# A change to a kernel

A Trainium2 kernel in raw Bass. Each change is traced through the code before it is run; then its result is given, and at the end why.

## The inputs

From the reference program:

~~~python
D_MODEL = 1024
BATCH = 1
SEQ = 512
DEPTH = 1
POOL_WIDTH = D_MODEL // 2
POOL_WINDOWS = (2, 4, 8, 16)
N_POOL_GROUPS = len(POOL_WINDOWS)
POOL_GROUP = POOL_WIDTH // N_POOL_GROUPS
HEAD_DIM = 64
N_HEADS = (D_MODEL // 2) // HEAD_DIM
N_KV = 2
HEADS_PER_KV = N_HEADS // N_KV
Q_WIDTH = N_HEADS * HEAD_DIM
KV_WIDTH = N_KV * HEAD_DIM
CMP_STRIDE = 16
CMP_BLOCK = 2 * CMP_STRIDE
CMP_HIDDEN = 4 * HEAD_DIM
SLC_BLOCK = 64
N_SELECT = 16
WINDOW = 512
Q_BLOCK = SLC_BLOCK
ALIBI_MAX = 8.0
MIX_SIZES = (POOL_WIDTH, Q_WIDTH, KV_WIDTH, KV_WIDTH, KV_WIDTH, KV_WIDTH, KV_WIDTH, KV_WIDTH, 3 * N_HEADS, 2 * D_MODEL)
MIX_IN = sum(MIX_SIZES)
V_SLOTS = (3, 5, 7)
D_FF = 2816
ALPHA = (2.0 * DEPTH) ** 0.25
BETA = (8.0 * DEPTH) ** -0.25
LN_EPS = 1e-5
NEG = -1e30
FORCE = 1e9
kernel_name = 'hybrid_pool_nsa_macaron_block'
~~~

The reference program's inputs, by name, type and shape:

~~~text
x: float32 [1, 512, 1024]
c: float32 [1, 1024]
ln_in_g: float32 [1024]
ln_in_b: float32 [1024]
w_ada: float32 [1, 1024, 9216]
b_ada: float32 [1, 9216]
ffn1_w_in: float32 [1, 1024, 5632]
ffn1_w_out: float32 [1, 2816, 1024]
ln1_g: float32 [1, 1024]
ln1_b: float32 [1, 1024]
w_mix_in: float32 [1, 1024, 3864]
pool_w: float32 [1, 4, 128, 128]
pool_scale: float32 [1, 512]
cmp_pos_k: float32 [1, 32, 64]
cmp_k_w1: float32 [1, 2048, 256]
cmp_k_w2: float32 [1, 256, 64]
cmp_pos_v: float32 [1, 32, 64]
cmp_v_w1: float32 [1, 2048, 256]
cmp_v_w2: float32 [1, 256, 64]
w_branch_a: float32 [1, 512, 1024]
w_branch_b: float32 [1, 512, 1024]
w_mix_out: float32 [1, 1024, 1024]
ln2_g: float32 [1, 1024]
ln2_b: float32 [1, 1024]
ffn2_w_in: float32 [1, 1024, 5632]
ffn2_w_out: float32 [1, 2816, 1024]
ln3_g: float32 [1, 1024]
ln3_b: float32 [1, 1024]
~~~

## The kernel

This version passes the check below. Parts that the changes do not touch are left out, as marked.

~~~python
import math
from contextlib import ExitStack
import numpy as np
import concourse.bass as bass
from concourse import mybir
F32 = mybir.dt.float32
F32R = mybir.dt.float32r
ALU = mybir.AluOpType
ACT = mybir.ActivationFunctionType
AX = mybir.AxisListType
P = 128
D = 1024
T = 512
KT = D // P
TT = T // P
F = 2816
FT = F // P
HEADS, HEAD = 8, 64
# ... lines 19 to 21 left out
N_CMP = T // STRIDE - 1
# ... lines 23 to 27 left out
NEG = -1e30
# ... lines 29 to 32 left out
IN_PANELS = 2 * FT
# ... lines 34 to 44 left out
C_BADA, C_LNG, C_LNB, C_PSCALE, C_C = 0, 72, 104, 136, 140
N_COLS = 148
LNS = 4
P_OFF = [0, 128, 384, 768]
P_LEN = 1280
PAIR_UNITS = [(j, br) for j in range(HPG) for br in range(2)]
NPU = len(PAIR_UNITS)
TURNS = [(0, (0, 1)), (1, (0, 1)), (2, (0,)), (2, (1,)), (3, (0,)), (3, (1,))]
TURN_BANK = [4, 5, 7]
PT_T = 3 * P
# ... lines 55 to 64 stand in the diff
O_X = SBUF_BASE
O_HHI = O_X + 4 * KT * T
O_HLO = O_HHI + 4 * KT * T
O_RAW = O_HLO + 4 * KT * T
O_WHI = O_RAW + 2 * 4096
O_WLO = O_WHI + 4 * 4096
O_ADARAW = O_WLO + 4 * 4096
O_ACC = O_ADARAW + 3 * 2048
O_SCR = O_ACC + 3 * 4096
O_REGION = O_SCR + 4 * 2048
O_CONST = O_REGION + 2 * FT * 4 * T
def need(eng, sem, value):
    if not isinstance(value, int) or value > 0:
        eng.wait_ge(sem, value)
def build(nc, xT, cols, ada_w, ada1, ffn_in, ffn_out, mix_w, pool_w, branch_w, mixout_w,
          w1, w2, pos, ident_in, dist_in, cbias_in, cmask_in, icnt_in, out):
    with ExitStack() as ctx:
        def at(name, shape, offset, dt=F32):
            return nc.alloc_sbuf_tensor_at(name, shape, dt, offset=offset)
        ctx.enter_context(nc.sbuf_tensor("whole", [P, 53200], F32))
        X = at("X", [P, KT, T], O_X)
        h_hi = at("h_hi", [P, KT, T], O_HHI, F32R)
# ... lines 87 to 89 left out
        w_lo = at("w_lo", [P, 4, 1024], O_WLO, F32R)
        ada_raw = at("ada_raw", [P, 3, 512], O_ADARAW)
        acc = at("acc", [P, 3, 1024], O_ACC)
        scr = at("scr", [P, 4, T], O_SCR)
        hbuf = at("hbuf", [P, KT, T], O_REGION + 20480)
        act_hi = at("act_hi", [P, FT, T], O_REGION, F32R)
        act_lo = at("act_lo", [P, FT, T], O_REGION + FT * 2048, F32R)
        ada_first = [at(f"ada_first{k}", [P, KT, 2 * P], O_REGION + (8192 * k if k < 2 else 20480 + 8192 * k))
# ... lines 98 to 104 stand in the diff
        qT = at("qT", [P, 4, T], R)
        kT = at("kT", [P, 2, T], R + 8192)
        V = at("V", [P, 2, TT, P], R + 12288)
        vT = at("vT", [P, 2, T], R + 16384)
        w1v = at("w1v", [P, PAIRS, 256], R)
        blocks = at("blocks", [P, 4, PAIRS // 2, 64], R + 20480)
        PT = at("PT", [P, 2, 2, PT_LEN], O_ADARAW)
        Pr = at("Pr", [P, 2, 2, P_LEN], R + 20480)
        pads = at("pads", [P, 4, 528], R + 30720)
        hidden = at("hidden", [P, 4, 64], R + 39168)
        cbias = at("cbias", [P, TT, HEADS, N_CMP], R + 40960)
        PcT = at("PcT", [P, GROUPS, T], R + 40960)
        dist = at("dist", [P, T], R + 45056)
        abias = [at("abias0", [P, 2, T], R + 47104), at("abias1", [P, 2, T], R + 16384)]
        Pc = at("Pc", [P, TT, HEADS, CPAD], R + 51200)
        cmask = at("cmask", [P, TT, CPAD], R + 55296)
        G = at("G", [P, TT, 24], R + 55808)
        nmax = at("nmax", [P, 64], R + 56192)
        psumv = at("psumv", [P, 64], R + 56448)
        pscl = at("pscl", [P, 64], R + 56704)
        cst = at("cst", [P, 3, 32], R + 56960)
        pool_hi = at("pool_hi", [P, 4, T], R + 57344, F32R)
        pool_lo = at("pool_lo", [P, 4, T], R + 65536, F32R)
        o_hi = at("o_hi", [P, 4, T], R + 73728, F32R)
        o_lo = at("o_lo", [P, 4, T], R + 81920, F32R)
        w1k = at("w1k", [P, PAIRS, 256], R + 73728)
        mixed_hi = at("mixed_hi", [P, KT, T], R, F32R)
        mixed_lo = at("mixed_lo", [P, KT, T], R + 16384, F32R)
        tab = at("tab", [P, 2, 2, T], R + 32768)
# ... lines 134 to 139 left out
        mod = at("mod", [P, 6, 8], o + 2432)
# ... lines 141 to 145 left out
        st = at("st", [P, 8, TT], o + 4352)
        colp = at("colp", [P, 24], o + 4480)
        assert o + 4576 <= 229344
        psum = ctx.enter_context(nc.psum_tensor("psum", [P, 8, T], F32))
        def bank(n, w=T):
            return psum[:, n, 0:w]
        def sem(name):
            return ctx.enter_context(nc.semaphore(name))
# ... lines 154 to 177 left out
        stats_small = sem("stats_small")
        rows_made = sem("rows_made")
        rows_ready = sem("rows_ready")
        rows_copied = sem("rows_copied")
# ... lines 182 to 188 left out
        first_cols = sem("first_cols")
        first_mod = sem("first_mod")
# ... lines 191 to 197 left out
        scaled = sem("scaled")
        xhat_done = sem("xhat_done")
        h_made = sem("h_made")
        h_hi_done = sem("h_hi_done")
# ... lines 202 to 206 left out
        hidden_made = sem("hidden_made")
# ... lines 208 to 254 left out
        N_ADA = {1: 6, "mix": 6, 2: 2}
        ADA_CHUNK = {1: 2, "mix": 5, 2: 8}
        ADA_SLOT = {1: [0, 0, 0], "mix": [16, 16, 16], 2: [32, 32, 32]}
        def ada_slot_count(phase, step, q):
            per = 2 if N_ADA[phase] == 6 else 1
# ... lines 260 to 265 left out
        def _(sp):
# ... lines 267 to 269 left out
            def ada_unit(phase, step, q):
                u = ADA_BASE[phase] + N_ADA[phase] * step + q
                need(sp, ada_used, u - (2 if N_ADA[phase] == 6 else 1))
                col = (ADA_CHUNK[phase] + q // 2) * 1024 + (q % 2) * 512
                sp.dma_start(ada_raw[:, q % 3, :], ada_w[step, :, col:col + 512]).then_inc(
                    ada_landed[q % 3], 16)
            def feed_forward(n):
                base = in_base(n)
                def step(it, with_ada, with_panels=True):
                    for j in range(4):
# ... lines 280 to 282 left out
                        if with_ada:
                            per = N_ADA[n]
# ... lines 285 to 304 left out
            for i in range(4):
                sp.dma_start(X[:, 2 * i:2 * i + 2, :], xT[:, 2 * i:2 * i + 2, :]).then_inc(
# ... lines 307 to 338 left out
            for i, m in enumerate(LAST_ORDER):
                sp.wait_ge(x_scaled, 8 * 3 + i + 1)
                sp.dma_start(out[m, :, :], X[:, m, :]).then_inc(out_stored, 16)
            sp.wait_ge(out_stored, 16 * KT)
        @block.gpsimd
        def _(gp):
            gp.memset(ones[:, :], 1.0).then_inc(memset_done, 1)
            gp.memset(cpad[:, :, :], 0.0).then_inc(memset_done, 1)
            def split(p, slot):
                gp.wait_ge(split_hi, p + 1)
                gp.tensor_tensor(w_lo[:, slot, :], raw[:, slot % 2, :], w_hi[:, slot, :].bitcast(F32),
                                 ALU.subtract).then_inc(split_done, 1)
# ... lines 351 to 378 left out
            for L, end in ((1, B_MIX), (2, B_FFN2)):
# ... lines 380 to 397 left out
                for m in range(KT):
                    gp.wait_ge(h_hi_done, 8 * L + m + 1)
                    gp.tensor_tensor(h_lo[:, m, :], hbuf[:, m, :], h_hi[:, m, :].bitcast(F32),
                                     ALU.subtract).then_inc(h_split, 1)
            splits(start, N_PANELS)
            gp.wait_ge(z_done, 8 * 3)
            for m in range(POOL_NORM, KT):
                gp.wait_ge(rows_copied, 2 * 1 + 1)
                gp.tensor_tensor(X[:, m, :], X[:, m, :], scr[:, 2, :], ALU.mult).then_inc(pool_scaled, 1)
                gp.wait_ge(rows_copied, 2 * 1 + 2)
                gp.wait_ge(pool_scaled, m - POOL_NORM + 1)
                gp.tensor_tensor(X[:, m, :], X[:, m, :], scr[:, 3, :], ALU.subtract).then_inc(xhat_pool, 1)
        @block.tensor
        def _(pe):
# ... lines 412 to 416 left out
            def panel_over_h(p, wslot, b, h_wait=None):
                pe.wait_ge(split_done, p + 1)
                for k in range(KT):
                    if h_wait is not None:
                        pe.wait_ge(h_split, h_wait + k + 1)
                    ins = product(bank(b), wslot, k, h_hi[:, k, :], h_lo[:, k, :], k == 0, k == KT - 1)
                ins.then_inc(panels_used, 1)
            def turn_modulation(s, b, taken):
                need(pe, ada_taken, taken)
                for m in range(8):
                    ins = pe.transpose(psum[:, b + m // 4, (m % 4) * P:(m % 4) * P + P],
# ... lines 428 to 449 stand in the diff
                for m in range(KT):
                    if m % 2 == 0:
                        pe.wait_ge(x_landed[m // 2], 16)
                    q = 32 * (m % 2)
                    pe.matmul(psum[q:q + 32, 0, :], ones[:, 0:32], X[:, m, :], start=(m < 2), stop=(m >= 6))
                    pe.wait_ge(x_squared if m % 2 else sq_done, m // 2 + 1)
# ... lines 456 to 461 stand in the diff
                    ins = pe.matmul(psum[:, 1, 2 * t:2 * t + 2], sqsum[:, t * P:(t + 1) * P], pick[:, :],
                                    start=True, stop=True)
                ins.then_inc(x_stats, 1)
# ... lines 465 to 471 stand in the diff
                for i, added in enumerate((s_added, q_added)):
                    pe.wait_ge(added, 7 * L)
                    for t in range(TT):
                        ins = pe.transpose(psum[:, 6 + i, t * P:(t + 1) * P],
                                           scr[:, i, t * P:(t + 1) * P], ident[:, :])
                    ins.then_inc(stats_ready, 1)
                for i in range(2):
                    pe.wait_ge(rows_made, 2 * L - 1 + i)
# ... lines 480 to 488 stand in the diff
                for i in range(FIRST * KT):
                    k, m = divmod(i, FIRST)
                    if m == 0:
                        if n == 1 and k + AHEAD < KT:
                            first_modulation_rows(k + AHEAD)
# ... lines 494 to 506 stand in the diff
                pe.wait_ge(ada_used, ADA_BASE[n] + 8 * N_ADA[n])
                zb = 0 if n == 1 else 16
                ada0 = 0 if n == 1 else 6
                def out_tiles(it):
                    for m4 in range(4):
                        m = 4 * it + m4
                        if it == 0 and m4 < N_ADA[n] // 2:
                            turn_modulation(m4, 6, ada0 + m4)
                        if not isinstance(it, int) or m >= 2:
                            pe.wait_ge(z_done, zb + m - 1)
                        k = 0
                        for j, kn in enumerate(OUT_SPLIT):
                            i = 3 * m4 + j
                            pe.wait_ge(split_done, ob + 12 * it + i + 1)
                            if it == 0 and m4 == 0:
                                pe.wait_ge(act_split, cb + k + kn)
                            for kk in range(kn):
                                ins = product(bank(4 + m4 % 2), i % 4, kk, act_hi[:, k, :],
                                              act_lo[:, k, :], k == 0, k == FT - 1)
                                k += 1
                            ins.then_inc(panels_used, 1)
                out_tiles(0)
                out_tiles(1)
                pe.wait_ge(ada_taken, ada0 + N_ADA[n] // 2)
                norm_stats(1 if n == 1 else 3)
# ... lines 532 to 543 stand in the diff
                n = MIX8.index(name)
                b = n % 2
                if n in (2, 3):
                    pe.wait_ge(kv_blocks, 4 * (n - 1))
                if n > 3:
                    pe.wait_ge(act_evac, n - 3)
                p = pidx[name]
                panel_over_h(p, p % 4, b, h_wait)
            k8_panel("kc", 8)
# ... lines 553 to 556 left out
            for kv in range(2):
                for i in range(PAIRS):
                    half = i // 8
                    ins = pe.matmul(psum[0:CROWS, 2, 256 * kv:256 * kv + 256],
# ... lines 561 to 565 left out
            for n in range(4):
                ins = pe.transpose(psum[:, 3, 64 * n:64 * n + CROWS], scr[0:CROWS, 0, P * n:P * n + P],
# ... lines 568 to 733 left out
            pe.wait_ge(ada_used, ADA_BASE["mix"] + 8 * N_ADA["mix"])
            for m in range(KT):
# ... lines 736 to 741 left out
                for k in range(KT):
                    if m == 0:
                        pe.wait_ge(br_split, k + 1)
                    ins = product(bank(m % 2), p % 4, k, mixed_hi[:, k, :], mixed_lo[:, k, :],
# ... lines 746 to 751 left out
        def _(act):
            chain = [0]
            def link(ins):
                chain[0] += 1
                ins.then_inc(act_chain, 1)
                act.wait_ge(act_chain, chain[0])
            def split(p, slot, filled):
                act.wait_ge(raw_landed[slot % 2], 16 * filled)
                need(act, panels_used, p - 3)
                act.activation(w_hi[:, slot, :], raw[:, slot % 2, :], ACT.Copy).then_inc(split_hi, 1)
            todo = [0]
            def split_before(used):
                while todo[0] < min(used + 3, N_PANELS):
                    p = todo[0]
                    split(p, p % 4, p // 2 + 1)
                    todo[0] += 1
            def wait_used(used):
                split_before(used)
                act.wait_ge(panels_used, used)
            def square(L, m):
                act.wait_ge(z_done, 8 * (L - 1) + m + 1)
                if m >= 2:
                    act.wait_ge(q_added, 7 * (L - 1) + max(m - 2, 1))
# ... lines 775 to 797 stand in the diff
                    def make_h(m):
                        act.wait_ge(xhat_done, 8 * L + m + 1)
                        if L == 0:
                            act.wait_ge(first_mod, m + 1)
# ... lines 802 to 812 stand in the diff
                                first_row(m + AHEAD)
                            for p in FIRST_SPLITS[m]:
                                split(p, p % 4, p // 2 + 1)
                                todo[0] += 1
                            if m + 1 < KT:
                                make_h(m + 1)
                                make_hi(m + 1)
                        else:
                            if m and m + 1 < KT:
                                make_h(m + 1)
                            make_hi(m)
                            if m == 0:
                                make_h(1)
                if L == 0:
                    act.wait_ge(mod_ready, 1)
                for m in range(KT) if L < 3 else LAST_ORDER:
                    if L == 3 and m >= POOL_NORM:
                        act.wait_ge(xhat_pool, m - POOL_NORM + 1)
                    else:
                        act.wait_ge(xhat_done, 8 * L + m + 1)
                    act.activation(X[:, m, :], X[:, m, :], ACT.Identity,
                                   bias=mod[:, 3, m:m + 1], scale=mod[:, 2, m:m + 1]).then_inc(x_scaled, 1)
            def feed_forward(n):
                base, cb = in_base(n), chunk_base(n)
                def chunk(it, c2, b=None):
                    c = 2 * it + c2
                    if not (isinstance(c, int) and c == 0):
                        act.wait_ge(hidden_made, cb + c)
                        act.activation(act_hi[:, c - 1, :] if isinstance(c, int) else
                                       act_hi[:, bass.ds(c - 1, 1), :].rearrange("p o t -> p (o t)"),
                                       scr[:, 1 - c2, :], ACT.Copy).then_inc(act_hi_done, 1)
                    if b is None:
                        split(base + 2 * c + 3, (2 * c2 + 3) % 4, base // 2 + c + 2)
                        act.wait_ge(panels_used, base + 2 * c + 1)
                    need(act, act_split, cb + c - 1)
                    act.activation(scr[:, c2, :], bank(2 * c2 if b is None else b), ACT.Tanh,
                                   scale=0.5).then_inc(tanh_done, 1)
                    if b is None:
                        split(base + 2 * c + 4, 2 * c2, base // 2 + c + 3)
# ... lines 852 to 866 left out
                act.wait_ge(hidden_made, cb + FT)
                act.activation(act_hi[:, FT - 1, :], scr[:, (FT - 1) % 2, :], ACT.Copy).then_inc(act_hi_done, 1)
# ... lines 869 to 874 left out
            act.activation(cact[:, :], colv[:, C_C:C_C + 8], ACT.Tanh, scale=0.5).then_inc(c_tanh, 1)
            for m in range(0, KT, 2):
                act.wait_ge(x_landed[m // 2], 16)
                act.activation(hbuf[:, m, :], X[:, m, :], ACT.Square).then_inc(sq_done, 1)
# ... lines 879 to 893 left out
            def taken(name):
# ... lines 895 to 897 left out
            for g in range(4):
                wait_used(taken(f"u{g}"))
# ... lines 900 to 903 left out
                act.activation(pads[:, g % 2, 16:528], bank(k8_bank(f"u{g}")), ACT.Copy).then_inc(act_evac, 1)
                if g >= 1:
                    act.wait_ge(pool_delta, g + 1)
                    act.activation(pool_hi[:, g - 1, :], pads[:, 2 + (g - 1) % 2, 16:528],
                                   ACT.Copy).then_inc(pool_hi_done, 1)
            act.wait_ge(pool_delta, 5)
            act.activation(pool_hi[:, 3, :], pads[:, 3, 16:528], ACT.Copy).then_inc(pool_hi_done, 1)
# ... lines 911 to 915 left out
            act.activation(sq, sq, ACT.Tanh, scale=GELU_A).then_inc(cmp_tanh, 1)
            wait_used(taken("gate"))
            act.activation(vT[:, 0, :], bank(k8_bank("gate")), ACT.Tanh, scale=0.5).then_inc(act_evac, 1)
            wait_used(taken("q0"))
            act.activation(qT[:, 0, :], bank(k8_bank("q0")), ACT.Copy, scale=HEAD ** -0.5).then_inc(act_evac, 1)
            for j in range(1, 4):
                wait_used(taken(f"q{j}"))
                act.activation(qT[:, j, :], bank(k8_bank(f"q{j}")), ACT.Copy, scale=HEAD ** -0.5).then_inc(act_evac, 1)
            act.wait_ge(cmp_shifted, 1)
            act.activation(Pc[:, :, :, 0:N_CMP], Pc[:, :, :, 0:N_CMP], ACT.Exp).then_inc(cmp_exp, 1)
            for br, name in enumerate(("kslc", "kwin")):
                wait_used(taken(name))
                act.activation(kT[:, br, :], bank(k8_bank(name)), ACT.Copy).then_inc(act_evac, 1)
# ... lines 929 to 935 left out
            def take_turned(u, i):
# ... lines 937 to 943 left out
                act.activation(dst, src, ACT.Copy).then_inc(turned_act, 1)
            def take_heads(j):
                act.wait_ge(o_made, 2 * j + 2)
                act.activation(o_hi[:, j, :], bank(O_BANK), ACT.Copy).then_inc(o_hi_done, 1)
            for t in range(TT):
                exps(0, t)
            for v, name in enumerate(("vslc", "vwin")):
                wait_used(taken(name))
                act.activation(vT[:, v, :], bank(k8_bank(name)), ACT.Copy).then_inc(act_evac, 1)
            for g in range(4):
                act.wait_ge(pool_mixed, g + 1) if g < 3 else act.wait_ge(panels_used, taken("poolw"))
                act.activation(pool_hi[:, g, :], bank(4 + g), ACT.Copy,
                               scale=colv[:, C_PSCALE + g:C_PSCALE + g + 1]).then_inc(poolout_hi, 1)
# ... lines 957 to 971 left out
            for m in range(KT):
                b = 4 * (m % 2)
                for q in range(2):
# ... lines 975 to 977 left out
                    act.activation(tab[:, m % 2, q, :], bank(b + q), ACT.Tanh, scale=0.5).then_inc(br_tanh, 1)
# ... lines 979 to 981 left out
                act.activation(mixed_hi[:, m, :], tab[:, m % 2, 0, :], ACT.Copy).then_inc(br_hi, 1)
# ... lines 983 to 994 left out
        def _(dve):
            chain = [0]
            def link(ins):
                chain[0] += 1
                ins.then_inc(dve_chain, 1)
                dve.wait_ge(dve_chain, chain[0])
            def sums(L, m):
# ... lines 1002 to 1007 left out
                dve.tensor_tensor(scr[:, 0, :], a, X[:, m, :], ALU.add).then_inc(s_added, 1)
            def squares(L, m):
# ... lines 1010 to 1014 left out
                a = scr[:, 2, :] if m == 1 else scr[:, 1, :]
                dve.tensor_tensor(scr[:, 1, :], a, scr[:, 2 + m % 2, :], ALU.add).then_inc(q_added, 1)
            def modulation(b, chunk):
                for i in range(2):
                    ins = dve.tensor_reduce(colp[:, 4 * i:4 * i + 4],
                                            bank(b + i).rearrange("p (m c) -> p m c", c=P), AX.X, ALU.add)
                link(ins)
                dve.tensor_tensor(ada[:, 8 * chunk:8 * chunk + 8], colp[:, 0:8],
                                  colv[:, C_BADA + 8 * chunk:C_BADA + 8 * chunk + 8],
                                  ALU.add).then_inc(ada_taken, 1)
            def norm_columns(L):
                g = colv[:, C_LNG + 8 * L:C_LNG + 8 * L + 8]
                b = colv[:, C_LNB + 8 * L:C_LNB + 8 * L + 8]
                if L < 3:
                    sh = ada[:, 24 * L:24 * L + 8]
                    sc = ada[:, 24 * L + 8:24 * L + 16]
                    link(dve.tensor_scalar(mod[:, 5, :], sc, 1.0, None, ALU.add))
                    dve.tensor_tensor(mod[:, 0, :], mod[:, 5, :], g, ALU.mult)
                    link(dve.tensor_tensor(mod[:, 1, :], mod[:, 5, :], b, ALU.mult))
                    dve.tensor_scalar(mod[:, 2, :], g, ALPHA, None, ALU.mult)
                    dve.tensor_scalar(mod[:, 3, :], b, ALPHA, None, ALU.mult)
                    dve.tensor_tensor(mod[:, 1, :], mod[:, 1, :], sh, ALU.add).then_inc(mod_ready, 1)
                else:
                    dve.tensor_scalar(mod[:, 2, :], g, 1.0, None, ALU.mult)
                    dve.tensor_scalar(mod[:, 3, :], b, 1.0, None, ALU.mult).then_inc(mod_ready, 1)
# ... lines 1040 to 1047 stand in the diff
                    for i in range(2):
                        dve.wait_ge(stats_ready, 2 * L - 1 + i)
                        ins = dve.tensor_reduce(st[:, 6 * i, :], bank(6 + i).rearrange("p (t c) -> p t c", c=P),
                                                AX.X, ALU.add)
                        if i == 0:
                            link(ins)
                            ins = dve.tensor_scalar(st[:, 0, :], st[:, 0, :], 1.0 / D, None, ALU.mult)
                        link(ins)
                    link(dve.tensor_tensor(st[:, 2, :], st[:, 0, :], st[:, 0, :], ALU.mult))
                    link(dve.scalar_tensor_tensor(st[:, 3, :], st[:, 6, :], 1.0 / D, st[:, 2, :], ALU.mult, ALU.subtract))
                dve.tensor_scalar(st[:, 3, :], st[:, 3, :], 0.0, EPS, ALU.max, ALU.add).then_inc(var_done, 1)
                dve.wait_ge(std_done, L + 1)
                link(dve.reciprocal(st[:, 5, :], st[:, 4, :]))
                link(dve.tensor_tensor(st[:, 6, :], st[:, 5, :], st[:, 5, :], ALU.mult))
# ... lines 1062 to 1070 stand in the diff
                                      ident[:, :].rearrange("p (o c) -> p o c", o=1).broadcast_to([P, TT, P]),
                                      st[:, row, :].rearrange("p (t o) -> p t o", o=1).broadcast_to([P, TT, P]),
                                      ALU.mult).then_inc(rows_made, 1)
            def normalize_tile(L, m):
                if m < (POOL_NORM if L == 3 else KT):
                    if L in (1, 2):
                        dve.wait_ge(rows_ready, 2 * L + 1)
                    else:
                        dve.wait_ge(rows_copied, 2 * (L // 3) + 1)
                    dve.tensor_tensor(X[:, m, :], X[:, m, :], bank(6) if L in (1, 2) else scr[:, 2, :],
                                      ALU.mult).then_inc(scaled, 1)
                if m >= 1:
                    if L in (1, 2):
                        dve.wait_ge(rows_ready, 2 * L + 2)
                    else:
                        dve.wait_ge(rows_copied, 2 * (L // 3) + 2)
                    dve.wait_ge(scaled, 8 * L + m)
                    dve.tensor_tensor(X[:, m - 1, :], X[:, m - 1, :], bank(7) if L in (1, 2) else scr[:, 3, :],
                                      ALU.subtract).then_inc(xhat_done, 1)
# ... lines 1090 to 1092 left out
            def ada_unit(phase, step, q):
                u = ADA_BASE[phase] + N_ADA[phase] * step + q
                dve.wait_ge(ada_landed[q % 3], 16 * ada_slot_count(phase, step, q))
                a = acc[:, q // 2, (q % 2) * 512:(q % 2) * 512 + 512]
                if isinstance(step, int):
                    sc = cact[:, step:step + 1]
                else:
                    sc = cact[:, bass.ds(step, 1)]
                if isinstance(step, int) and step == 0:
                    dve.tensor_scalar(a, ada_raw[:, q % 3, :], sc, None, ALU.mult).then_inc(ada_used, 1)
                else:
                    dve.wait_ge(ada_used, u - N_ADA[phase] + 1)
                    dve.scalar_tensor_tensor(a, ada_raw[:, q % 3, :], sc, a, ALU.mult, ALU.add).then_inc(ada_used, 1)
            def feed_forward(n):
                base, cb = in_base(n), chunk_base(n)
                def lo(c, b):
                    dve.wait_ge(act_hi_done, cb + c + 1)
                    if isinstance(c, int):
                        hi, lo_ = act_hi[:, c, :], act_lo[:, c, :]
                    else:
                        hi = act_hi[:, bass.ds(c, 1), :].rearrange("p o t -> p (o t)")
                        lo_ = act_lo[:, bass.ds(c, 1), :].rearrange("p o t -> p (o t)")
                    dve.tensor_tensor(lo_, scr[:, b, :], hi.bitcast(F32), ALU.subtract).then_inc(act_split, 1)
                def chunk(it, c2, with_ada, b=None):
                    c = 2 * it + c2
                    if not (isinstance(c, int) and c == 0):
                        lo(c - 1, 1 - c2)
                    dve.wait_ge(tanh_done, cb + c + 1)
# ... lines 1121 to 1133 stand in the diff
                    chunk(c // 2, c % 2, c >= 2, 2 * c)
                with dve.Fori(2, KT) as it:
                    chunk(it, 0, True)
                    chunk(it, 1, True)
                with dve.Fori(KT, FT // 2) as it:
                    chunk(it, 0, False)
                    chunk(it, 1, False)
                lo(FT - 1, (FT - 1) % 2)
            def residual(L, gate_chunk, factor, used):
# ... lines 1143 to 1145 left out
                for m in range(KT):
# ... lines 1147 to 1151 left out
                    if m == 0:
                        dve.wait_ge(ada_taken, cols0 + 1)
                        link(dve.tensor_scalar(mod[:, 4, :], ada[:, 8 * gate_chunk:8 * gate_chunk + 8], factor,
# ... lines 1155 to 1161 left out
                    dve.scalar_tensor_tensor(X[:, m, :], bank(y_bank + m % 2), mod[:, 4, m:m + 1], X[:, m, :],
                                             ALU.mult, ALU.add).then_inc(z_done, 1)
# ... lines 1164 to 1170 left out
            link(dve.scalar_tensor_tensor(cact[:, :], cact[:, :], 1.0, colv[:, C_C:C_C + 8], ALU.add, ALU.mult))
            link(dve.tensor_scalar(cact[:, :], cact[:, :], 0.5, None, ALU.mult))
            dve.wait_ge(memset_done, 2)
            dve.tensor_copy(cpad[:, :, 0:1], cact[:, :].rearrange("p (r o) -> p r o", o=1)).then_inc(cpad_made, 1)
            g0, b0 = colv[:, C_LNG:C_LNG + 8], colv[:, C_LNB:C_LNB + 8]
            link(dve.tensor_scalar(first_b[:, :], colv[:, C_BADA + 8:C_BADA + 16], 1.0, None, ALU.add))
            dve.tensor_scalar(mod[:, 2, :], g0, ALPHA, None, ALU.mult)
            dve.tensor_scalar(mod[:, 3, :], b0, ALPHA, None, ALU.mult).then_inc(mod_ready, 1)
            for m in range(1, KT, 2):
                dve.wait_ge(x_landed[m // 2], 16)
                dve.tensor_tensor(hbuf[:, m, :], X[:, m, :], X[:, m, :], ALU.mult).then_inc(x_squared, 1)
            dve.wait_ge(x_summed, 1)
# ... lines 1183 to 1189 stand in the diff
                                         ALU.add, ALU.mult)
                dve.scalar_tensor_tensor(mod[:, 1, k:k + 1], shift_, colv[:, C_BADA + k:C_BADA + k + 1],
                                         mod[:, 5, k:k + 1], ALU.add, ALU.add).then_inc(first_mod, 1)
            def first_low(k):
                dve.wait_ge(h_hi_done, k + 1)
# ... lines 1195 to 1217 stand in the diff
            norm(1)
            norm_tiles(1)
            def taken(name):
                return B_MIX + MIX.index(name) + 1
            dve.wait_ge(h_split, 16)
            for i in range(4):
                ins = dve.memset(pads[:, i, 0:16], 0.0)
            ins.then_inc(pool_delta, 1)
            dve.memset(Pc[:, :, :, N_CMP:CPAD], 0.0)
            for kv, name in enumerate(("kc", "vc")):
                dve.wait_ge(panels_used, taken(name))
                for half in range(2):
                    for r in range(2):
                        for g in range(GROUPS):
                            src = psum[64 * g:64 * g + 64, kv, r:T:2].rearrange("p (n i) -> p i n", i=8)
                            dst = blocks[64 * r:64 * r + 64, 2 * kv + half, :, 32 * g:32 * g + 32]
                            pp = posv[64 * r:64 * r + 64, kv:kv + 1, 8 * half:8 * half + 8]\
                                .rearrange("p o i -> p i o").broadcast_to([64, 8, 32])
                            ins = dve.tensor_tensor(dst, src, pp, ALU.add)
                            if r == 1:
                                ins.then_inc(kv_blocks, 1)
            for g, w in enumerate(WINDOWS):
# ... lines 1240 to 1244 left out
                link(dve.tensor_tensor(s[:, 1:528], u[:, 1:528], u[:, 0:527], ALU.add))
                step = 2
                cur, oth = s, scr[:, 2:4, :].rearrange("p a t -> p (a t)")
# ... lines 1248 to 1256 left out
                dve.tensor_tensor(s[:, 16:32], head, u[:, 16:32], ALU.subtract).then_inc(pool_delta, 1)
                if g >= 1:
                    dve.wait_ge(pool_hi_done, g)
                    dve.tensor_tensor(pool_lo[:, g - 1, :], pads[:, 2 + (g - 1) % 2, 16:528],
                                      pool_hi[:, g - 1, :].bitcast(F32), ALU.subtract).then_inc(pool_split, 1)
            dve.wait_ge(pool_hi_done, 4)
            dve.tensor_tensor(pool_lo[:, 3, :], pads[:, 3, 16:528],
                              pool_hi[:, 3, :].bitcast(F32), ALU.subtract).then_inc(pool_split, 1)
# ... lines 1265 to 1271 left out
            dve.scalar_tensor_tensor(scr[0:CROWS, 0, :], sq, 1.0, hb, ALU.add, ALU.mult).then_inc(cmp_act, 1)
# ... lines 1273 to 1285 left out
            dve.tensor_scalar(G[:, :, :], gt, 0.5, 0.5, ALU.mult, ALU.add).then_inc(gates_taken, 1)
# ... lines 1287 to 1352 left out
            def take_heads(j):
                dve.wait_ge(o_hi_done, j + 1)
                dve.tensor_tensor(o_lo[:, j, :], bank(O_BANK), o_hi[:, j, :].bitcast(F32),
                                  ALU.subtract).then_inc(o_split, 1)
# ... lines 1357 to 1360 left out
            for v in range(2):
                dve.wait_ge(v_turned, v + 1)
                dve.tensor_copy(V[:, v, :, :].rearrange("p t c -> p (t c)"), bank(2 + v)).then_inc(v_taken, 1)
            for g in range(4):
                dve.wait_ge(poolout_hi, g + 1)
                dve.scalar_tensor_tensor(pool_lo[:, g, :], bank(4 + g), colv[:, C_PSCALE + g:C_PSCALE + g + 1],
                                         pool_hi[:, g, :].bitcast(F32), ALU.mult, ALU.subtract).then_inc(poolout_split, 1)
            for g in range(GROUPS):
                dve.wait_ge(cmp_PT, g + 1)
                dve.tensor_copy(PcT[:, g, :], bank(4 + g)).then_inc(cmp_PT_taken, 1)
# ... lines 1371 to 1389 left out
            def mixed_lo_part(m):
                dve.wait_ge(br_hi, m + 1)
                dve.tensor_tensor(mixed_lo[:, m, :], tab[:, m % 2, 0, :], mixed_hi[:, m, :].bitcast(F32),
                                  ALU.subtract).then_inc(br_split, 1)
            for m in range(KT):
# ... lines 1395 to 1398 left out
                for q in range(2):
                    dve.wait_ge(br_tanh, 2 * m + q + 1)
                    dve.scalar_tensor_tensor(tab[:, m % 2, q, :], tab[:, m % 2, q, :], 1.0, bank(b + 2 + q),
                                             ALU.add, ALU.mult).then_inc(br_gated, 1)
                dve.wait_ge(br_gated, 2 * m + 2)
                dve.tensor_tensor(tab[:, m % 2, 0, :], tab[:, m % 2, 0, :], tab[:, m % 2, 1, :],
                                  ALU.add).then_inc(br_mixed, 1)
# ... lines 1406 to 1417 left out
def _constants():
# ... lines 1419 to 1425 left out
    cb = np.where(d[:, None, :] < 0, NEG, -slopes[None, :, None] * d[:, None, :]).astype(np.float32)
    cb = cb.reshape(TT, P, HEADS, N_CMP).transpose(1, 0, 2, 3)
# ... lines 1428 to 1436 left out
    at = {f"u{g}": np.arange(P) + P * g for g in range(4)}
# ... lines 1438 to 1440 left out
        at[n] = np.arange(P) + kv0 + P * i
# ... lines 1442 to 1480 left out
    ins = {}
    for name in arrays:
        arrays[name] = np.ascontiguousarray(arrays[name])
        ins[name] = nc.dram_tensor(f"in_{name}", arrays[name].shape, F32, kind="ExternalInput").ap()
# ... lines 1485 to 1490 left out
~~~

## The check

Each version is built for the chip and then run in the instruction-level simulator with its race detector on. The run must end, and the outputs must be finite and agree with the reference within bounds. A version can fail by a data race, a semaphore race, a deadlock, NaN or inf, wrong values, a read of memory that it has not written, or a refusal by the build. The simulator fills memory that was never written with NaN and refuses most reads of bytes that still belong to an earlier tile. The race detector takes semaphore waits and drains, with what follows from them, as order. Queue order serves between TensorE's matmuls and transposes, except in the row-tile case below; on another engine it does not order a compute instruction's write after an earlier compute instruction's read, whatever the distance. It also counts as data races, when nothing orders them, two engines on one PSUM bank and 32-partition quadrant, reads included; two matmuls from different row tiles of one tiling mode into one bank and quadrant; and two Pool instructions in which different Q7 cores both read or both write the same 16 partitions, the cores being counted from each operand's start partition. A wait on an engine's compute instruction covers its earlier compute instructions. Most reads of SBUF or PSUM bytes last written under another tensor's name are refused, padding included.

## Change 1, to the kernel above

~~~diff
--- before.py
+++ after.py
@@ -55,10 +55,11 @@
 PT_LEN = 13 * P
 O_BANK = 6
 FIRST = 6
-FIRST_LOADS = [("a", 0), ("p", 0), ("a", 1), ("p", 1), ("a", 2), ("p", 2), ("a", 3), ("a", 4), ("p", 3), ("a", 5),
-               ("a", 6), ("a", 7), ("p", 4), ("p", 5), ("p", 6)]
+FIRST_LOADS = [("p", 0), ("a", 0), ("a", 1), ("a", 2), ("a", 3), ("p", 1), ("a", 4), ("a", 5), ("p", 2), ("a", 6),
+               ("a", 7), ("p", 3), ("p", 4), ("p", 5), ("p", 6)]
 FIRST_SPLITS = [[2], [3], [4], [5], [], [6], [], []]
-AHEAD = 2
+AHEAD = 4
+FIRST_BANK = [6, 7, 4, 5, 6, 7, 6, 7]
 POOL_NORM = 5
 LAST_ORDER = [0, 1, 5, 2, 3, 6, 4, 7]
 SBUF_BASE = 16512
@@ -98,7 +99,7 @@
                      for k in range(KT)]
         R = O_REGION
         cpad = at("cpad", [P, KT, 32], R + 86016)
-        arow = at("arow", [P, 2, 2 * P], R + 87040)
+        arow = at("arow", [P, KT, 2 * P], O_ACC)
         sqsum = at("sqsum", [P, T], R + 16384)
         pick = at("pick", [P, 2], R + 89088)
         first_b = at("first_b", [P, 8], R + 89600)
@@ -428,22 +429,22 @@
                                        acc[:, s, m * P:(m + 1) * P], ident[:, :])
                 ins.then_inc(ada_cols, 1)
             def first_modulation_rows(k):
-                b = 6 + k % 2
+                b = FIRST_BANK[k]
                 pe.wait_ge(ada0_landed[k], 16)
                 if k == 0:
                     pe.wait_ge(cpad_made, 1)
-                if k >= 2:
-                    pe.wait_ge(first_mod, k - 1)
+                if k >= AHEAD:
+                    pe.wait_ge(first_mod, k - AHEAD + 1 if k < 6 else k - 1)
                 for r in range(KT):
                     q = r % 4
                     ins = pe.matmul(psum[32 * q:32 * q + 32, b, 0:2 * P], cpad[:, r, :],
                                     ada_first[k][:, r, :], start=(r < 4), stop=(r >= 4))
                 ins.then_inc(first_rows, 1)
             def first_modulation_cols(k):
-                b = 6 + k % 2
+                b = FIRST_BANK[k]
                 pe.wait_ge(first_rows_taken, k + 1)
                 for i in range(2):
-                    ins = pe.matmul(psum[:, b, 2 * P + 2 * i:2 * P + 2 * i + 2], arow[:, k % 2, P * i:P * i + P],
+                    ins = pe.matmul(psum[:, b, 2 * P + 2 * i:2 * P + 2 * i + 2], arow[:, k, P * i:P * i + P],
                                     ones[:, 0:2], start=True, stop=True)
                 ins.then_inc(first_cols, 1)
             def first_norm():
@@ -456,6 +457,7 @@
                     ins = pe.matmul(psum[64 + q:96 + q, 0, :], ones[:, 0:32], hbuf[:, m, :],
                                     start=(m < 2), stop=(m >= 6))
                 ins.then_inc(x_summed, 1)
+            def first_norm_columns():
                 pe.wait_ge(pick_made, 5)
                 pe.wait_ge(x_sums_taken, 1)
                 for t in range(TT):
@@ -465,7 +467,7 @@
             def first_norm_row(i):
                 pe.wait_ge(stats_small, i + 1)
                 for t in range(TT):
-                    ins = pe.matmul(psum[:, 2 + i, t * P:(t + 1) * P], st[:, (5, 7)[i], t:t + 1].broadcast_to([P, P]),
+                    ins = pe.matmul(psum[:, 2 + i, t * P:(t + 1) * P], st[:, (0, 5)[i], t:t + 1].broadcast_to([P, P]),
                                     ident[:, :], start=True, stop=True)
                 ins.then_inc(rows_ready, 1)
             def norm_stats(L):
@@ -480,9 +482,9 @@
                     pe.matmul(bank(6 + i), ones[:, :], scr[:, i, :], start=True, stop=True).then_inc(rows_ready, 1)
             def feed_forward(n):
                 base, cb = in_base(n), chunk_base(n)
-                def chunk(it, c2, b):
+                def chunk(it, c2, b, taken=None):
                     c = 2 * it + c2
-                    need(pe, hidden_made, cb + c - 1 if b == 2 * c2 else 0)
+                    need(pe, hidden_made, cb + c - 1 if taken is None else taken)
                     for gu in range(2):
                         panel_over_h(base + 2 * c + gu, 2 * c2 + gu, b + gu)
                 h0 = 0 if n == 1 else 16
@@ -494,13 +496,19 @@
                         pe.wait_ge(h_split, h0 + k + 1)
                     if m == 3 and n == 1 and k + AHEAD < KT:
                         first_modulation_cols(k + AHEAD)
+                    if n == 1 and i == 2:
+                        pe.wait_ge(rows_copied, 2)
+                    if n == 1 and i in (4, 5):
+                        pe.wait_ge(first_mod, i - 1)
                     if i % 8 == 0:
                         pe.wait_ge(split_done, base + i // 8 + 1)
                     ins = product(bank(m), (i // 8) % 4, i % 8, h_hi[:, k, :], h_lo[:, k, :], k == 0, k == KT - 1)
                     if i % 8 == 7:
                         ins.then_inc(panels_used, 1)
-                chunk(1, 1, 6)
-                with pe.Fori(2, FT // 2) as it:
+                chunk(1, 1, 6, 0)
+                chunk(2, 0, 0, cb + 1)
+                chunk(2, 1, 2, cb + 2)
+                with pe.Fori(3, FT // 2) as it:
                     chunk(it, 0, 0)
                     chunk(it, 1, 2)
                 ob = base + IN_PANELS
@@ -532,12 +540,16 @@
             pe.wait_ge(memset_done, 1)
             first_norm()
             first_modulation_rows(0)
+            first_norm_columns()
+            first_modulation_rows(1)
             pe.wait_ge(const_landed, 16 * 4)
             first_norm_row(0)
+            first_norm_row(1)
             first_modulation_cols(0)
-            first_norm_row(1)
-            first_modulation_rows(1)
             first_modulation_cols(1)
+            for k in range(2, AHEAD):
+                first_modulation_rows(k)
+                first_modulation_cols(k)
             feed_forward(1)
             pidx = {name: B_MIX + i for i, name in enumerate(MIX)}
             def k8_panel(name, h_wait=None):
@@ -775,23 +787,19 @@
                 act.activation(scr[:, 2 + m % 2, :], X[:, m, :], ACT.Square).then_inc(sq_done, 1)
             def first_row(k):
                 act.wait_ge(first_rows, k + 1)
-                if k >= 2:
-                    act.wait_ge(first_cols, k - 1)
-                act.activation(arow[:, k % 2, :], psum[:, 6 + k % 2, 0:2 * P],
+                act.activation(arow[:, k, :], psum[:, FIRST_BANK[k], 0:2 * P],
                                ACT.Copy).then_inc(first_rows_taken, 1)
             def norm(L):
+                if L == 0:
+                    first_row(0)
                 act.wait_ge(var_done, L + 1)
                 act.activation(st[:, 4, :], st[:, 3, :], ACT.Sqrt).then_inc(std_done, 1)
                 if L == 0:
-                    first_row(0)
-                    split(1, 1, 1)
-                    todo[0] = 2
-                if L in (0, 3):
+                    first_row(1)
+                if L == 3:
                     for i in range(2):
                         act.wait_ge(rows_ready, 2 * L + i + 1)
-                        act.activation(scr[:, 2 + i, :], bank((6 if L else 2) + i), ACT.Copy).then_inc(rows_copied, 1)
-                if L == 0:
-                    first_row(1)
+                        act.activation(scr[:, 2 + i, :], bank(6 + i), ACT.Copy).then_inc(rows_copied, 1)
                 if L:
                     act.wait_ge(mod_ready, L + 1)
                 if L < 3:
@@ -802,11 +810,22 @@
                         act.activation(hbuf[:, m, :], X[:, m, :], ACT.Identity,
                                        bias=mod[:, 1, m:m + 1], scale=mod[:, 0, m:m + 1]).then_inc(h_made, 1)
                     def make_hi(m):
-                        act.wait_ge(h_made, 8 * L + m + 1)
+                        act.wait_ge(h_made, 8 * L + m)
                         act.activation(h_hi[:, m, :], hbuf[:, m, :], ACT.Copy).then_inc(h_hi_done, 1)
-                    make_h(0)
                     if L == 0:
-                        make_hi(0)
+                        act.wait_ge(scaled, 1)
+                        act.activation(scr[:, 2, :], bank(2), ACT.Copy).then_inc(rows_copied, 1)
+                        act.wait_ge(xhat_done, 1)
+                        act.wait_ge(first_mod, 1)
+                        act.activation(h_hi[:, 0, :], X[:, 0, :], ACT.Identity,
+                                       bias=mod[:, 1, 0:1], scale=mod[:, 0, 0:1]).then_inc(h_hi_done, 1)
+                        act.activation(scr[:, 3, :], bank(3), ACT.Copy).then_inc(rows_copied, 1)
+                        split(1, 1, 1)
+                        todo[0] = 2
+                        for k in range(2, AHEAD):
+                            first_row(k)
+                    else:
+                        make_h(0)
                     for m in range(KT):
                         if L == 0:
                             if m + AHEAD < KT:
@@ -1040,8 +1059,9 @@
             def norm(L):
                 if L == 0:
                     dve.wait_ge(x_stats, 1)
-                    link(dve.tensor_copy(st[:, 0:2, :].rearrange("p i t -> p t i"),
-                                         psum[:, 1, 0:2 * TT].rearrange("p (t i) -> p t i", i=2)))
+                    dve.tensor_copy(st[:, 0:2, :].rearrange("p i t -> p t i"),
+                                    psum[:, 1, 0:2 * TT].rearrange("p (t i) -> p t i", i=2)).then_inc(stats_small, 1)
+                    dve.wait_ge(stats_small, 1)
                     link(dve.tensor_tensor(st[:, 2, :], st[:, 0, :], st[:, 0, :], ALU.mult))
                     link(dve.tensor_tensor(st[:, 3, :], st[:, 1, :], st[:, 2, :], ALU.subtract))
                 else:
@@ -1062,9 +1082,11 @@
                 link(dve.tensor_tensor(st[:, 6, :], st[:, 6, :], st[:, 3, :], ALU.mult))
                 link(dve.tensor_scalar(st[:, 6, :], st[:, 6, :], -0.5, 1.5, ALU.mult, ALU.add))
                 dve.tensor_tensor(st[:, 5, :], st[:, 5, :], st[:, 6, :], ALU.mult).then_inc(stats_small, 1)
+                if L == 0:
+                    return
                 dve.wait_ge(stats_small, 2 * L + 1)
                 dve.tensor_tensor(st[:, 7, :], st[:, 0, :], st[:, 5, :], ALU.mult).then_inc(stats_small, 1)
-                for i, row in enumerate((5, 7)) if L else ():
+                for i, row in enumerate((5, 7)):
                     if i:
                         dve.wait_ge(stats_small, 2 * L + 2)
                     dve.tensor_tensor(scr[:, i, :].rearrange("p (t c) -> p t c", c=P),
@@ -1121,13 +1143,17 @@
                     b0 = 2 * c2 if b is None else b
                     dve.scalar_tensor_tensor(scr[:, c2, :], scr[:, c2, :], 1.0, bank(b0),
                                              ALU.add, ALU.mult).then_inc(gated, 1)
-                    if with_ada:
-                        per = N_ADA[n] // 2
-                        for q in range(per * c2, per * c2 + per):
+                    per = N_ADA[n] // 2
+                    units = range(per * c2, per * c2 + per) if with_ada else ()
+                    if b is None:
+                        for q in units:
                             ada_unit(n, it, q)
                     dve.wait_ge(gated, cb + c + 1)
                     dve.wait_ge(panels_used, base + (FIRST if b is not None and b < FIRST else 2 * c + 2))
                     dve.tensor_tensor(scr[:, c2, :], scr[:, c2, :], bank(b0 + 1), ALU.mult).then_inc(hidden_made, 1)
+                    if b is not None:
+                        for q in units:
+                            ada_unit(n, it, q)
                 for q in range(N_ADA[n]):
                     ada_unit(n, 0, q)
                 for c in range(4):
@@ -1183,7 +1209,7 @@
             dve.tensor_copy(sqsum[:, :], bank(0)).then_inc(x_sums_taken, 1)
             def first_columns(k):
                 dve.wait_ge(first_cols, k + 1)
-                shift_, scale_ = psum[:, 6 + k % 2, 2 * P:2 * P + 1], psum[:, 6 + k % 2, 2 * P + 2:2 * P + 3]
+                shift_, scale_ = psum[:, FIRST_BANK[k], 2 * P:2 * P + 1], psum[:, FIRST_BANK[k], 2 * P + 2:2 * P + 3]
                 link(dve.scalar_tensor_tensor(mod[:, 5, k:k + 1], scale_, first_b[:, k:k + 1], b0[:, k:k + 1],
                                               ALU.add, ALU.mult))
                 dve.scalar_tensor_tensor(mod[:, 0, k:k + 1], scale_, first_b[:, k:k + 1], g0[:, k:k + 1],
@@ -1195,23 +1221,34 @@
                 dve.tensor_tensor(h_lo[:, k, :], hbuf[:, k, :], h_hi[:, k, :].bitcast(F32),
                                   ALU.subtract).then_inc(h_split, 1)
             def first_tile(m):
-                dve.wait_ge(rows_copied, 1)
-                dve.tensor_tensor(X[:, m, :], X[:, m, :], scr[:, 2, :], ALU.mult).then_inc(scaled, 1)
-                dve.wait_ge(rows_copied, 2)
+                if m == 0:
+                    dve.wait_ge(rows_ready, 1)
+                else:
+                    dve.wait_ge(rows_copied, 2)
+                dve.tensor_tensor(X[:, m, :], X[:, m, :], scr[:, 2, :] if m else bank(2),
+                                  ALU.subtract).then_inc(scaled, 1)
+                if m == 0:
+                    dve.wait_ge(rows_ready, 2)
                 dve.wait_ge(scaled, m + 1)
-                dve.tensor_tensor(X[:, m, :], X[:, m, :], scr[:, 3, :], ALU.subtract).then_inc(xhat_done, 1)
+                dve.tensor_tensor(X[:, m, :], X[:, m, :], scr[:, 3, :] if m else bank(3),
+                                  ALU.mult).then_inc(xhat_done, 1)
             norm(0)
+            first_tile(0)
             first_columns(0)
-            first_tile(0)
+            dve.wait_ge(xhat_done, 1)
+            dve.wait_ge(first_mod, 1)
+            link(dve.tensor_scalar(hbuf[:, 0, :], X[:, 0, :], mod[:, 0, 0:1], mod[:, 1, 0:1], ALU.mult, ALU.add))
+            first_low(0)
             first_columns(1)
+            first_columns(2)
             first_tile(1)
-            first_low(0)
+            first_columns(3)
             for m in range(1, KT):
                 if m + 1 < KT:
                     first_tile(m + 1)
                 first_low(m)
-                if m + 1 < KT:
-                    first_columns(m + 1)
+                if m - 1 + AHEAD < KT:
+                    first_columns(m - 1 + AHEAD)
             feed_forward(1)
             ob1 = B_FFN1 + IN_PANELS
             residual(1, 2, 0.25, lambda m: ob1 + 3 * m + 3)
~~~

### Trace

1. Hunks in order.
 - Constants: load order, AHEAD 2→4, FIRST_BANK over banks 4 to 7.
 - arow: 8 slots of 1 KiB at O_ACC.
 - PE modulation rows/cols: bank table, new first_mod waits.
 - first_norm is split in two; broadcast rows come from st 0 and 5.
 - PE chunk gets `taken`; the first-pass loop gets rows_copied and first_mod waits; two chunks are peeled and Fori starts at 3.
 - PE prologue is reordered.
 - ACT norm: row copies move, h_hi[0] comes straight from X, make_hi waits one lower.
 - DVE norm(0): stats_small moves to the copy, st 7 is dropped.
 - DVE chunk: where `b` is given, ada units follow hidden_made.
 - DVE first_tile subtracts then multiplies; tile 0 reads banks 2 and 3; hbuf[0] is made on DVE.

2. Does arow collide with acc? arow takes 8 × 256 × 4 = 8192 bytes of acc's 12288. The first printed acc writer is DVE `ada_unit(n, 0, q)` in feed_forward(1), after `first_columns(7)` waited first_cols 8. PE's reads of arow[7] precede that increment, and ACT's write precedes PE through first_rows_taken. Step 0 writes acc by tensor_scalar with q 0 to 5, all 3 × 1024 columns, so later transposes read bytes under acc's name. Each arow slot is used once, so the dropped first_cols wait on ACT protected nothing that remains.

3. Are the modulation banks free on reuse? k=0..7 use 6,7,4,5,6,7,6,7. rows(4) waits first_mod 1 (k=0 done with bank 6); rows(5) waits 2; rows(6) waits 5, the k=4 read; rows(7) waits 6. The first_mod increment sits on the last of three DVE instructions reading the bank, and covers the earlier ones. ACT's bank read precedes cols(k) by `first_rows_taken, k + 1`. Products into banks 4 and 5 at i=4,5 wait first_mod 3 and 4, exactly k=2 and k=3. Chunk 3 writes banks 6 and 7 after h_split 8, incremented by first_low(7), later on DVE than first_columns(7) at m=4. Every reuse has its wait.

4. Statistics counts. stats_small becomes 1 at the copy of st 0 and 1, and 2 at the final st 5. `first_norm_row(0)` reads st 0 after 1; row 1 reads st 5 after 2. L=1 waits 3, its own st 5 multiply: the total per norm stays 2. Bank 1 is read by that copy, and PE's product into bank 1 comes after stats_small 1. Bank 0 was read before x_sums_taken, which first_norm_columns awaits. The matmul of a broadcast stationary column with ident gives st[j] in every row, so bank 2 holds the mean and bank 3 the reciprocal deviation. `(x - mean) * rstd` is the normalised value, with one PSUM input per instruction.

5. Banks 2 and 3 have three users. DVE subtract reads bank 2 after rows_ready 1, then scaled=1. ACT copies bank 2 after `scaled, 1`. DVE multiply reads bank 3, then xhat_done=1, and ACT copies bank 3 after `xhat_done, 1`. PE writes bank 2 at i=2 after rows_copied 2. No engine pair shares a bank unordered. Tiles m ≥ 1 read scr 2 and 3 after rows_copied 2. Norm 3 adds two more copies, so waits of 3 and 4 still fit.

6. h for m=0. ACT waits xhat_done 1 and first_mod 1, then writes h_hi[0] from X. DVE waits the same, writes hbuf[0] with a link, and first_low(0) waits h_hi_done 1. hbuf[0] earlier held squares read by PE, but DVE has waited x_summed. The two engines may round differently by an fp32 ulp, harmless. ACT later overwrites X[0] in place: its own read and DVE's read both precede first_mod 8 by first_low(0)'s wait and the link, and ACT waited first_mod 8 in make_h(7). The write-after-read is ordered, not merely queued.

7. h_made totals. L=0 makes 7 (m=1..7), and make_hi(m) waits m: 1 at m=1, 7 at m=7. L=1 make_h(0) gives 8, and make_hi(0) waits 8; m=1 waits 9, its own. L=2 begins at 16, awaits 16. The minus one is consistent. h_hi_done stays 8 per norm.

8. Prologue deadlock? PE: rows 0, columns, rows 1, norm rows 0 and 1, cols 0 and 1, rows 2, cols 2, rows 3, cols 3. ACT: row 0, Sqrt, row 1, bank copies, split 1, rows 2 and 3. DVE: norm, tile 0, columns 0, low 0, columns 1 and 2, tile 1, columns 3. cols(1) needs ACT row 1, which needs PE's rows 1 and, through the Sqrt ahead of it, var_done. ACT's h_hi[0] needs columns 0, which needs cols(0). cols(2) needs ACT row 2, behind split(1), which needs panel 1 landed. Everything refers backwards.

9. Loop trips. ACT m=0 takes row 4: PE rows(4) at i=0 needs first_mod 1. PE i=3 cols(4) needs rows_taken 5, supplied. i=6 rows(5) needs first_mod 2. ACT m=2 needs rows(6) at i=12, which needs first_mod 5 from DVE m=1, whose cols(4) ran at i=3. ACT m=3 needs rows(7) at i=18, with first_mod 6 from DVE m=2 and cols(5) at i=9. Before i=18, PE needs h_split 3 and split_done 3: both come from ACT m=0 and 1. cols(7) at i=21 feeds columns 7 at DVE m=4, needed by ACT make_h(7) at m=6. Split(4) at m=2 needs panels_used 1, reached at i=7; split(6) at m=5 needs 3, reached at i=23, k=3.

10. Load order: the SP loop consuming FIRST_LOADS is left out. With the natural raw-slot waits, p2 needs split 0 and stands before a6, a7; p3 needs split 1, which needs p1, loaded after a3. No ada load stands behind a panel needing it. Splits 2, 3 and 4 follow in ACT m=0,1,2 for p4, p5 and p6.

11. Do peeled chunks overwrite unread banks? c=0..3 use banks 0-1, 2-3, 4-5, 6-7. c=4 writes 0-1 after hidden_made cb+1, which follows tanh_done of c=0 and the read of bank 1. c=5 writes 2-3 after cb+2. The loop starts at c=6 waiting cb+5, c=4's reader; the last c=21 waits cb+20. Weight slots 0,1,2,3 for panels 8 to 11 match `2 * c2 + gu`. Loop trips 3..10 cover c up to 21. The second feed-forward uses the same banks without modulation waits.

12. DVE ada units for c=2,3 keep their order, and hidden_made only comes earlier. ada_used waits compare with unchanged counts, so no circular wait arises.

13. Weighing: no printed line shows a fault. The riskiest new access is PE's product into bank 2 after DVE and ACT both read it; `pe.wait_ge(rows_copied, 2)` with ACT's `scaled, 1` closes it. The residual risk is the unseen SP loop. A pass is forecast.

Verdict before the run: it passes the check (chance of passing: 88 in 100).

### Result

The version passed the check. It also gave the right result on a Trainium2 chip.

## Why change 1 passed

A near version failed with a data race:

~~~text
PsumBankConflict: PSUM bank conflict (core 0): Activation READ(psum) and the earlier DVE READ(psum) both use PSUM bank 2, partitions 0-31, and nothing orders them: the earlier instruction is DVE instruction #26 and engine Activation is only synchronized with DVE instructions through #20.
Prior Instruction I-6328 : DVE TensorTensor wait:S[rows_ready]>=1 out=[dt.float32@X_49_set:[[4096, 128], [1, 512]]] in=[dt.float32@X_49_set:[[4096, 128], [1, 512]], dt.float32@psum_set+1024:[[4096, 128], [1, 512]]] op=AluOpType.subtract  update:S[scaled]++1
[cut]
~~~

From that version to this one:

~~~diff
--- before.py
+++ after.py
@@ -797,8 +797,8 @@
                 if L == 0:
                     first_row(1)
-                if L in (0, 3):
+                if L == 3:
                     for i in range(2):
                         act.wait_ge(rows_ready, 2 * L + i + 1)
-                        act.activation(scr[:, 2 + i, :], bank((6 if L else 2) + i), ACT.Copy).then_inc(rows_copied, 1)
+                        act.activation(scr[:, 2 + i, :], bank(6 + i), ACT.Copy).then_inc(rows_copied, 1)
                 if L:
                     act.wait_ge(mod_ready, L + 1)
@@ -814,8 +814,11 @@
                         act.activation(h_hi[:, m, :], hbuf[:, m, :], ACT.Copy).then_inc(h_hi_done, 1)
                     if L == 0:
+                        act.wait_ge(scaled, 1)
+                        act.activation(scr[:, 2, :], bank(2), ACT.Copy).then_inc(rows_copied, 1)
                         act.wait_ge(xhat_done, 1)
                         act.wait_ge(first_mod, 1)
                         act.activation(h_hi[:, 0, :], X[:, 0, :], ACT.Identity,
                                        bias=mod[:, 1, 0:1], scale=mod[:, 0, 0:1]).then_inc(h_hi_done, 1)
+                        act.activation(scr[:, 3, :], bank(3), ACT.Copy).then_inc(rows_copied, 1)
                         split(1, 1, 1)
                         todo[0] = 2
~~~

The easiest place to break is banks 2 and 3. PE fills them, DVE's `first_tile(0)` reads them directly, and ACT copies them into `scr`. In this version ACT runs `act.wait_ge(scaled, 1)` before copying `bank(2)`, and `scaled` reaches 1 only on DVE's subtract from bank 2. It runs `act.wait_ge(xhat_done, 1)` before copying `bank(3)`, and `xhat_done` reaches 1 only on DVE's multiply. PE then waits `rows_copied, 2` before its product into bank 2 at i = 2, so both readers are finished.

The near version copied both banks in the `L in (0, 3)` loop after `rows_ready` alone. DVE's subtract waits on the same semaphore, so nothing ordered the two readers. The message names that pair: an ACT read and DVE #26, the subtract with `update:S[scaled]++1`, on bank 2, while ACT was synchronised only through #20. The bank 3 pair had the same shape, but the message does not name it.

The deciding rule is in the message and in the skill's PSUM page: two engines may not use one bank and quadrant at once, reads against reads included. The page measures that collision as a hardware error with mostly wrong data in the readers. The near version on a chip: not run.

The trace in hindsight. The forecast was right. Step 5 decided it: it treated two reads of one bank as needing order and closed them with `scaled, 1`, `xhat_done, 1` and `rows_copied, 2`. Recounted: bank reuse waits 1, 2, 5 and 6 for rows 4 to 7; product waits 3 and 4 at i = 4 and 5; `h_made` 7 after the first norm; PE loop waits cb+5 at c = 6 and cb+20 at c = 21. Step 10 rested on the left-out SP loop and on assumed raw-slot waits; the simulator and chip runs settle that this load order completes.

To carry over. When a change lets a second engine read a PSUM bank directly while another engine copies that bank out, check for a wait between the two readers; a shared wait on the producer does not order them.
